# A change to a kernel

A Trainium2 kernel in Tile. Each change is traced through the code before it is run; then its result is given, and at the end why.

## The reference

~~~python
import jax, jax.numpy as jnp
from jax import lax
import numpy as np
D_MODEL = 1024
BATCH = 1
SEQ = 512
DEPTH = 2
N_META = 16
MIX_WIDTH = D_MODEL
ATTN_WIDTH = MIX_WIDTH // 2
CONV_WIDTH = MIX_WIDTH - ATTN_WIDTH
HEAD_DIM = 64
N_Q_HEADS = ATTN_WIDTH // HEAD_DIM
N_KV_HEADS = 2
GROUP = N_Q_HEADS // N_KV_HEADS
KV_WIDTH = N_KV_HEADS * HEAD_DIM
CONV_GROUPS = 8
CONV_K = 3
WINDOW = 128
BLOCK = 128
LEAD_PAD = BLOCK - N_META
ROPE_THETA = 500000.0
ROT_DIM = HEAD_DIM // 4
D_FF = 4 * D_MODEL
IN_WIDTH = ATTN_WIDTH + 2 * KV_WIDTH + 3 * CONV_WIDTH
EPS = 1e-6
kernel_name = 'hymba_swa_sink_shortconv_sandwich'
def rmsnorm(x, g):
    x32 = x.astype(jnp.float32)
    y = x32 * lax.rsqrt(jnp.mean(x32 * x32, axis=-1, keepdims=True) + EPS)
    return y.astype(x.dtype) * g.astype(x.dtype)
def rope_tables(n_pos):
    pos = jnp.arange(n_pos, dtype=jnp.float32)
    inv_freq = jnp.power(jnp.float32(ROPE_THETA), -jnp.arange(0, ROT_DIM, 2, dtype=jnp.float32) / ROT_DIM)
    ang = pos[:, None] * inv_freq[None, :]
    return jnp.cos(ang), jnp.sin(ang)
def partial_rope(t, cos, sin):
    half = ROT_DIM // 2
    t32 = t[..., :ROT_DIM].astype(jnp.float32)
    t1, t2 = t32[..., :half], t32[..., half:]
    c, s = cos[None, :, None, :], sin[None, :, None, :]
    rot = jnp.concatenate([t1 * c - t2 * s, t2 * c + t1 * s], axis=-1).astype(t.dtype)
    return jnp.concatenate([rot, t[..., ROT_DIM:]], axis=-1)
def sliding_window_gqa_sinks(q, k, v, sink):
    bsz, L = q.shape[0], q.shape[1]
    pad = ((0, 0), (LEAD_PAD, 0), (0, 0), (0, 0))
    q, k, v = jnp.pad(q, pad), jnp.pad(k, pad), jnp.pad(v, pad)
    Lp = L + LEAD_PAD
    nb = Lp // BLOCK
    qb = q.reshape(bsz, nb, BLOCK, N_KV_HEADS, GROUP, HEAD_DIM)
    def band(t):
        tb = t.reshape(bsz, nb, BLOCK, N_KV_HEADS, HEAD_DIM)
        prev = jnp.pad(tb, ((0, 0), (1, 0), (0, 0), (0, 0), (0, 0)))[:, :-1]
        return jnp.concatenate([prev, tb], axis=2)
    kw, vw = band(k), band(v)
    s = jnp.einsum('bnqhgd,bnkhd->bnhgqk', qb, kw,
                   preferred_element_type=jnp.float32) * (HEAD_DIM ** -0.5)
    blk = jnp.arange(nb)[:, None, None]
    qpos = blk * BLOCK + jnp.arange(BLOCK)[None, :, None]
    kpos = (blk - 1) * BLOCK + jnp.arange(2 * BLOCK)[None, None, :]
    mask = (kpos <= qpos) & (qpos - kpos < WINDOW) & (kpos >= LEAD_PAD)
    s = jnp.where(mask[None, :, None, None], s, -jnp.inf)
    sk = sink.astype(jnp.float32).reshape(1, 1, N_KV_HEADS, GROUP, 1, 1)
    m = jnp.maximum(jnp.max(s, axis=-1, keepdims=True), sk)
    e = jnp.exp(s - m)
    p = e / (jnp.sum(e, axis=-1, keepdims=True) + jnp.exp(sk - m))
    o = jnp.einsum('bnhgqk,bnkhd->bnqhgd', p.astype(v.dtype), vw)
    return o.reshape(bsz, Lp, N_Q_HEADS * HEAD_DIM)[:, LEAD_PAD:]
def short_gated_conv(b_gate, c_gate, h, w):
    u = c_gate * h
    y = lax.conv_general_dilated(u, w[:, None, :].astype(u.dtype), window_strides=(1,),
                                 padding=[(CONV_K - 1, 0)],
                                 dimension_numbers=('NWC', 'WIO', 'NWC'),
                                 feature_group_count=CONV_WIDTH)
    return b_gate * y
def setup_inputs(seed: int = 0) -> dict:
    key = jax.random.key(seed)
    ks = jax.random.split(key, 16)
    f32 = jnp.float32
    def nrm(k, shape, scale):
        return jax.random.normal(k, shape, f32) * scale
    def gain(k, shape):
        return 1.0 + 0.05 * jax.random.normal(k, shape, f32)
    return {
        'x': nrm(ks[0], (BATCH, SEQ, D_MODEL), 1.0),
        'meta_tokens': nrm(ks[1], (N_META, D_MODEL), 1.0),
        'mix_pre_g': gain(ks[2], (DEPTH, D_MODEL)),
        'w_in': nrm(ks[3], (DEPTH, D_MODEL, IN_WIDTH), D_MODEL ** -0.5),
        'conv_w': nrm(ks[4], (DEPTH, CONV_K, CONV_WIDTH), CONV_K ** -0.5),
        'sinks': nrm(ks[5], (DEPTH, N_Q_HEADS), 0.5),
        'attn_out_g': gain(ks[6], (DEPTH, ATTN_WIDTH)),
        'conv_out_g': gain(ks[7], (DEPTH, CONV_WIDTH)),
        'w_out': nrm(ks[8], (DEPTH, MIX_WIDTH, D_MODEL), MIX_WIDTH ** -0.5),
        'mix_post_g': gain(ks[9], (DEPTH, D_MODEL)),
        'mlp_pre_g': gain(ks[10], (DEPTH, D_MODEL)),
        'w_up': nrm(ks[11], (DEPTH, D_MODEL, D_FF), D_MODEL ** -0.5),
        'w_down': nrm(ks[12], (DEPTH, D_FF, D_MODEL), D_FF ** -0.5),
        'mlp_post_g': gain(ks[13], (DEPTH, D_MODEL)),
    }
def reference(x, meta_tokens, mix_pre_g, w_in, conv_w, sinks, attn_out_g, conv_out_g,
              w_out, mix_post_g, mlp_pre_g, w_up, w_down, mlp_post_g):
    bsz = x.shape[0]
    meta = jnp.broadcast_to(meta_tokens[None].astype(x.dtype), (bsz, N_META, D_MODEL))
    h = jnp.concatenate([meta, x], axis=1)
    L = h.shape[1]
    cos, sin = rope_tables(L)
    s_q = ATTN_WIDTH
    s_k = s_q + KV_WIDTH
    s_v = s_k + KV_WIDTH
    s_b = s_v + CONV_WIDTH
    s_c = s_b + CONV_WIDTH
    for l in range(DEPTH):
        a = rmsnorm(h, mix_pre_g[l])
        proj = a @ w_in[l]
        q = proj[..., :s_q].reshape(bsz, L, N_Q_HEADS, HEAD_DIM)
        k = proj[..., s_q:s_k].reshape(bsz, L, N_KV_HEADS, HEAD_DIM)
        v = proj[..., s_k:s_v].reshape(bsz, L, N_KV_HEADS, HEAD_DIM)
        b_gate = proj[..., s_v:s_b]
        c_gate = proj[..., s_b:s_c]
        hc = proj[..., s_c:]
        q = partial_rope(q, cos, sin)
        k = partial_rope(k, cos, sin)
        y_attn = sliding_window_gqa_sinks(q, k, v, sinks[l])
        y_conv = short_gated_conv(b_gate, c_gate, hc, conv_w[l])
        y = jnp.concatenate([rmsnorm(y_attn, attn_out_g[l]),
                             rmsnorm(y_conv, conv_out_g[l])], axis=-1)
        h = h + rmsnorm(y @ w_out[l], mix_post_g[l])
        a = rmsnorm(h, mlp_pre_g[l])
        f = jnp.square(jax.nn.relu(a @ w_up[l])) @ w_down[l]
        h = h + rmsnorm(f, mlp_post_g[l])
    return h[:, N_META:]
_drawn_inputs = setup_inputs
def setup_inputs(seed=0):
    import zlib
    import numpy as np
    out = dict(_drawn_inputs(seed))
    spreads = {}
    factors = {'sinks': 8.0}
    for name, (base, spread) in spreads.items():
        noise = np.random.default_rng([zlib.crc32(name.encode()), seed]).standard_normal(out[name].shape)
        drawn = base * np.exp(spread * noise) if base else spread * noise
        out[name] = __import__('jax').numpy.asarray(drawn.astype(out[name].dtype))
    for name, factor in factors.items():
        out[name] = (out[name] * factor).astype(out[name].dtype)
    return out
~~~

## The kernel

This version passes the check below. Lines that stand in the diff are not repeated here, as marked.

~~~python
from contextlib import ExitStack
import numpy as np
import concourse.bass as bass
from concourse import mybir
from concourse._compat import with_exitstack
F32 = mybir.dt.float32
F32R = mybir.dt.float32r
AF = mybir.ActivationFunctionType
ALU = mybir.AluOpType
AX = mybir.AxisListType
P = 128
D = 1024
KT = D // P
NM = 16
L = 528
LP = 640
PAD = 112
DFF = 4096
NCH = 4
WBUFS = 5
SLEAD = 0
PERIODS = [2, 2, 2, 2, 2, 2, 2, 2]
EPS = 1e-6
NEG = -1.0e30
RA = (0, 272)
RB = (272, 528)
XA = (16, 272)
G_PRE, G_ATT, G_CONV, G_POST, G_MPRE, G_MPOST, G_CW, G_N = 0, 8, 12, 16, 24, 32, 40, 52
@with_exitstack
def trunk_kernel(ctx, tc, xT, gains, sinkb, sinkm, rope, masks, maskm, ident_in, w_in, w_out, w_up, w_down, outT):
    nc = tc.nc
    ACT, DVE, POOL, PE = nc.scalar, nc.vector, nc.gpsimd, nc.tensor
    ACT.preload_act_table_set("natural_log_exp_and_others")
    cp = ctx.enter_context(tc.tile_pool(name="cp", bufs=1))
    wp = ctx.enter_context(tc.tile_pool(name="wp", bufs=1))
    tp = ctx.enter_context(tc.tile_pool(name="tp", bufs=1))
    pp = ctx.enter_context(tc.tile_pool(name="pp", bufs=8, space=bass.MemoryType.PSUM))
    def bank():
        return pp.tile([P, 512], F32, tag="ps", name="ps")
    def tmp(w=272):
        return tp.tile([P, 272], F32, tag="t", name="t", bufs=8)[:, :w]
    h = cp.tile([P, KT, L], F32, name="h")
    z = cp.tile([P, KT, L], F32, name="z")
    a_hi = cp.tile([P, KT, L], F32R, name="a_hi")
# ... lines 45 to 64 stand in the diff
    blocks = []
    for l in range(2):
        blocks += [("in", l, 512), ("in", l, 640)]
        blocks += [("q", l, j) for j in range(4)]
        for jp in range(2):
            for base in (1280, 1792, 768):
                blocks += [("in", l, base + 256 * jp + 128 * m) for m in range(2)]
        blocks += [("out", l, m) for m in range(8)]
        for c in range(NCH):
            blocks += [("up", l, 8 * c + m) for m in range(8)]
            blocks += [("down", l, (c, m)) for m in range(8)]
    prepared = []
    used = [0]
    def prep():
        if len(prepared) == len(blocks):
            return
        kind, l, sub = blocks[len(prepared)]
        raw = wp.tile([P, KT, P], F32, tag="wraw", name="wraw", bufs=2)
        hi = wp.tile([P, KT, P], F32R, tag="whi", name="whi", bufs=WBUFS)
        lo = wp.tile([P, KT, P], F32R, tag="wlo", name="wlo", bufs=WBUFS)
        dma = nc.sync.dma_start
        if kind == "in":
            dma(raw, w_in[l].rearrange("(k p) m -> p k m", p=P)[:, :, sub:sub + P])
        elif kind == "q":
            src = w_in[l].rearrange("(k p) m -> p k m", p=P)
            for g in range(2):
                c0 = 256 * g + 64 * sub
                dma(raw[:, :, 64 * g:64 * g + 64], src[:, :, c0:c0 + 64])
        elif kind == "out":
            col = slice(P * sub, P * sub + P)
            for g in range(2):
                dma(raw[g * 64:(g + 1) * 64, 0:4, :],
                    w_out[l, g * 256:(g + 1) * 256, col].rearrange("(j p) m -> p j m", p=64))
            dma(raw[:, 4:8, :], w_out[l, 512:1024, col].rearrange("(k p) m -> p k m", p=P))
        elif kind == "up":
            dma(raw, w_up[l].rearrange("(k p) m -> p k m", p=P)[:, :, P * sub:P * sub + P])
        else:
            c, m = sub
            dma(raw, w_down[l, c * 1024:(c + 1) * 1024, P * m:P * m + P].rearrange("(k p) m -> p k m", p=P))
        for i in range(2):
            ks = slice(4 * i, 4 * i + 4)
            ACT.activation(hi[:, ks, :], raw[:, ks, :], AF.Copy)
            DVE.tensor_tensor(lo[:, ks, :], raw[:, ks, :], hi[:, ks, :].bitcast(F32), ALU.subtract)
        prepared.append((hi, lo))
    def wtile():
        hi, lo = prepared[used[0]]
        used[0] += 1
        return hi, lo
    def mm3(ps, whi, wlo, ahi, alo, first, last):
        PE.matmul(ps, whi, ahi, start=first, stop=False)
        PE.matmul(ps, whi, alo, start=False, stop=False)
        PE.matmul(ps, wlo, ahi, start=False, stop=last)
    def mms(items, act, hooks={}):
        banks = [bank() for _ in items]
        for k in range(KT):
            ahi, alo = act(k)
            for (w, (t0, t1), _), ps in zip(items, banks):
                mm3(ps[:, :t1 - t0], w[0][:, k, :], w[1][:, k, :], ahi[:, t0:t1], alo[:, t0:t1], k == 0, k == KT - 1)
            if k in hooks:
                hooks[k]()
        return [lambda ev=ev, ps=ps, n=t1 - t0: ev(ps[:, :n]) for (_, (t0, t1), ev), ps in zip(items, banks)]
    def gemm(item, act):
        for ev in mms([item], act):
            ev()
    def act_a(k):
        return a_hi[:, k, :], a_lo[:, k, :]
    def act_f(k):
        return f_hi[:, k, :], f_lo[:, k, :]
    def act_y(k):
        s = k + 4 if k < 4 else k - 4
        return f_hi[:, s, :], f_lo[:, s, :]
    def meansq(acc, which):
        n = acc.shape[1]
        ps = bank()[:, :n]
        PE.matmul(ps, ones[:, which, :], acc, start=True, stop=True)
        return ps
    def chain(w, out):
        n = out.shape[1]
        ln, y0, t1 = tmp(n), tmp(n), tmp(n)
        ACT.activation(ln, w, AF.Ln, scale=-2.0, bias=epst)
        ACT.activation(y0, ln, AF.Exp, scale=-0.5)
        ACT.activation(t1, y0, AF.Square)
        DVE.scalar_tensor_tensor(t1, w, -0.5 * EPS, t1, ALU.add, ALU.mult)
# ... lines 148 to 153 stand in the diff
    def add_sq(name, first, src, r, eng=None):
        t0, t1 = r
        acc = accs[name][:, t0:t1]
        if first:
            ACT.activation(acc, src, AF.Square)
        else:
            sq = tmp(t1 - t0)
            ACT.activation(sq, src, AF.Square)
            (eng or DVE).tensor_tensor(acc, acc, sq, ALU.add)
    def split(hi, lo, src):
        ACT.activation(hi, src, AF.Copy)
        DVE.tensor_tensor(lo, src, hi.bitcast(F32), ALU.subtract)
    def pre_rstd(r):
        t0, t1 = r
        chain(meansq(accs["h"][:, t0:t1], 0), rt[:, t0:t1])
    class Post:
        def __init__(self, l, col, r, nxt):
            self.l, self.col, self.r, self.nxt = l, col, r, nxt
            self.late = None
        def start(self):
            t0, t1 = self.r
            self.s = stile(t1 - t0)
            chain(meansq(accs["z"][:, t0:t1], 0), self.s)
        def step(self, k):
            t0, t1 = self.r
            hk = h[:, k, t0:t1]
            t = tmp(t1 - t0)
            c = self.col + k
            DVE.scalar_tensor_tensor(t, z[:, k, t0:t1], gt[:, self.l, c:c + 1], self.s, ALU.mult, ALU.mult)
            DVE.tensor_tensor(hk, hk, t, ALU.add)
            if self.nxt is None:
                nc.sync.dma_start(outT.rearrange("(k p) t -> p k t", p=P)[:, k, t0 - NM:t1 - NM], hk)
                return
            l2, c2 = self.nxt
            g = gt[:, l2, c2 + k:c2 + k + 1]
            ACT.activation(a_hi[:, k, t0:t1], hk, AF.Copy, scale=g)
            add_sq("h", k == 0, hk, self.r, POOL)
            self.flush()
            def late():
                DVE.scalar_tensor_tensor(a_lo[:, k, t0:t1], hk, g, a_hi[:, k, t0:t1].bitcast(F32), ALU.mult, ALU.subtract)
            self.late = late
        def flush(self):
            if self.late:
                self.late()
            self.late = None
        def steps(self, i):
            self.step(2 * i)
            self.step(2 * i + 1)
            if i == 3:
                self.flush()
    ACT.dma_start(gt, gains)
    xv = xT.rearrange("(k p) t -> p k t", p=P)
    for k in range(0, KT, 2):
        ACT.dma_start(h[:, k:k + 2, :], xv[:, k:k + 2, :])
    POOL.memset(ones[:, 0, :], -0.5 / 1024)
    POOL.memset(ones[:, 1, :], -0.5 / 512)
    POOL.memset(epst, EPS)
    new_acc("h")
    prep()
    for k in range(KT):
        g = gt[:, 0, G_PRE + k:G_PRE + k + 1]
        ACT.activation(a_hi[:, k, :], h[:, k, :], AF.Copy, scale=g)
        DVE.scalar_tensor_tensor(a_lo[:, k, :], h[:, k, :], g, a_hi[:, k, :].bitcast(F32), ALU.mult, ALU.subtract)
        if k == 0:
            POOL.tensor_tensor(accs["h"], h[:, k, :], h[:, k, :], ALU.mult)
        else:
            for t0, t1 in (RA, RB):
                sq = tmp(t1 - t0)
                POOL.tensor_tensor(sq, h[:, k, t0:t1], h[:, k, t0:t1], ALU.mult)
                DVE.tensor_tensor(accs["h"][:, t0:t1], accs["h"][:, t0:t1], sq, ALU.add)
        if k in (1, 3, 5, 7):
            prep()
    POOL.dma_start(ident, ident_in)
    POOL.dma_start(sb, sinkb)
# ... lines 228 to 237 stand in the diff
        for m in range(4):
            gemm((w[m], rA, z_evac(4 + m, rA, add, True)), act)
        prep()
        pA, pB = post(rA), post(rB)
        for m in range(4):
            ev, = mms([(w[m], rB, z_evac(4 + m, rB, add, True))], act)
            if m == 0:
                pA.start()
            pA.steps(m)
            ev()
            prep()
        if nxt is None:
            pB.start()
# ... lines 251 to 270 stand in the diff
        t0, t1 = r
        def ev(ps):
            zz = z[:, m, t0:t1]
            if add:
                DVE.tensor_tensor(zz, zz, ps, ALU.add)
                if final:
                    add_sq("z", m == 0, zz, r)
            else:
                ACT.activation(zz, ps, AF.Copy)
                if final:
                    add_sq("z", m == 0, ps, r)
        return ev
    class Mixer:
        def __init__(self, l):
# ... lines 285 to 322 stand in the diff
            def ev(ps):
                vT = tp.tile([P, L + 2], F32, tag="u", name="u", bufs=2)
                pad = PAD if n == 0 else 0
                if pad:
                    POOL.memset(vT[:, :pad], 0.0)
                DVE.tensor_tensor(vT[:, pad:pad + t1 - t0], ps, rt[:, t0:t1], ALU.mult)
                b0, nb = (0, 3) if n == 0 else (3, 2)
                def later():
                    bk = bank()
                    for b in range(nb):
                        PE.transpose(bk[:, b * P:(b + 1) * P], vT[:, b * P:(b + 1) * P], ident)
                    split(v_hi[:, b0:b0 + nb, :], v_lo[:, b0:b0 + nb, :],
                          bk[:, :nb * P].rearrange("p (b c) -> p b c", b=nb))
                self.v_later.append(later)
# ... lines 337 to 389 stand in the diff
            plo = tp.tile([P, 512], F32R, tag="plo", name="plo", bufs=2)
            return phi[:, :n], plo[:, :n]
        def transp(i, g):
            S = sbufs.pop((i, g))
            pbufs[(i, g)] = []
            for kb in range(2):
                bk = bank()
                for j in range(4):
                    PE.transpose(bk[:, j * P:(j + 1) * P], S[:, j, kb * P:(kb + 1) * P], ident)
                phi, plo = pT(512)
                split(phi, plo, bk)
                pbufs[(i, g)].append((phi, plo))
        def attend(i, g):
            ybk = bank()
            for kb, (phi, plo) in enumerate(pbufs.pop((i, g))):
                mm3(ybk, v_hi[:, i + kb, :], v_lo[:, i + kb, :], phi, plo, kb == 0, kb == 1)
            q0 = NM + 128 * i
            rows = slice(g * 64, (g + 1) * 64)
# ... lines 408 to 419 stand in the diff
            bk = bank()
            for g in range(2):
                PE.transpose(bk[:, g * 64:(g + 1) * 64], S[:, g, :], ident[:64, :64])
            phi, plo = pT(P)
            split(phi, plo, bk[:, :P])
            pbufs["m"] = (phi, plo)
        def meta_attend():
            phi, plo = pbufs.pop("m")
            ybk = bank()
            mm3(ybk[:, :P], v_hi[:, 0, :], v_lo[:, 0, :], phi, plo, True, True)
            for g in range(2):
                rows = slice(g * 64, (g + 1) * 64)
                ACT.activation(yat[rows, 0:4, 0:NM], ybk[rows, rows].rearrange("p (j q) -> p j q", j=4), AF.Copy)
        us = {}
        def c_evac(j, r):
            t0, t1 = r
            def ev(ps):
                if j not in us:
                    us[j] = tp.tile([P, L + 2], F32, tag="u", name="u", bufs=2)
                    POOL.memset(us[j][:, 0:2], 0.0)
                DVE.tensor_tensor(us[j][:, 2 + t0:2 + t1], ps, r2[:, t0:t1], ALU.mult)
            return ev
        def h_evac(j, r):
            t0, t1 = r
            def ev(ps):
                u = us[j][:, 2 + t0:2 + t1]
                DVE.tensor_tensor(u, u, ps, ALU.mult)
            return ev
        def b_evac(j, r):
            t0, t1 = r
            def ev(ps):
# ... lines 451 to 478 stand in the diff
            for j in range(4):
                add_sq("a", j == 0, yat[:, j, t0:t1], r)
        def attn_norm(n):
# ... lines 482 to 491 stand in the diff
                if kind == "b" and jp == 1:
                    t = [t[0], t[2], t[1], t[3]]
                plan += t
# ... lines 495 to 514 stand in the diff
            if n == 3:
                put(pos + 1, lambda: attn_sums(xr[0]))
                put(pos + 2, attn_norm(0))
            if n == 7:
                put(pos + 1, lambda: attn_sums(RB))
# ... lines 520 to 535 stand in the diff
                f()
# ... lines 537 to 542 stand in the diff
        evs = mms([(w[m], xr[0], z_evac(m, xr[0], False, True)) for m in range(4)], act_y,
                  {1: attn_norm(1), 3: conv_norm(1)})
        for ev in evs:
            ev()
# ... lines 547 to 553 stand in the diff
            u, f = tmp(t1 - t0), tmp(t1 - t0)
            DVE.scalar_tensor_tensor(u, ps, 0.0, rt[:, t0:t1], ALU.max, ALU.mult)
            ACT.activation(f, u, AF.Square)
            split(f_hi[:, m, t0:t1], f_lo[:, m, t0:t1], f)
# ... lines 558 to 598 stand in the diff
    ang = (pos[None, :] * inv[:, None]).astype(np.float32)
    c, s = np.cos(ang).astype(np.float32), np.sin(ang).astype(np.float32)
    t = np.zeros((2, P, L), np.float32)
    t[0] = 1.0
    for b in (0, 64):
        t[0, b:b + 8], t[0, b + 8:b + 16] = c, c
        t[1, b:b + 8], t[1, b + 8:b + 16] = -s, s
    return t
# ... lines 607 to 617 stand in the diff
def kernel(**inputs):
    import concourse.bacc as _bacc
    import concourse.tile as _tile
    from concourse.bass_utils import run_bass_kernel_spmd as _run
    a = {k: np.asarray(v) for k, v in inputs.items()}
    xT = np.ascontiguousarray(np.concatenate([a["meta_tokens"], a["x"][0]], axis=0).T)
    att = a["attn_out_g"].reshape(2, 2, 4, 64).transpose(1, 3, 0, 2).reshape(P, 2, 4)
    cw = a["conv_w"].reshape(2, 3, 4, P).transpose(3, 0, 1, 2).reshape(P, 2, 12)
    gains = np.ascontiguousarray(np.concatenate(
        [_columns(a["mix_pre_g"]), att, _columns(a["conv_out_g"]), _columns(a["mix_post_g"]),
         _columns(a["mlp_pre_g"]), _columns(a["mlp_post_g"]), cw], axis=2))
    sinkb = np.ascontiguousarray(np.broadcast_to(a["sinks"][None], (P, 2, 8)))
    sinkm = np.ascontiguousarray(np.repeat(a["sinks"].reshape(2, 2, 4).transpose(2, 0, 1), NM, axis=0))
    masks, maskm = _masks()
    arrays = {
        "xT": xT, "gains": gains, "sinkb": sinkb, "sinkm": sinkm, "rope": _rope_tables(), "masks": masks,
        "maskm": maskm, "ident": np.eye(P, dtype=np.float32),
        "w_in": np.ascontiguousarray(a["w_in"]), "w_out": np.ascontiguousarray(a["w_out"]),
        "w_up": np.ascontiguousarray(a["w_up"]), "w_down": np.ascontiguousarray(a["w_down"]),
    }
    nc = _bacc.Bacc("TRN2", target_bir_lowering=False, num_devices=1)
    args = [nc.dram_tensor(f"in_{n}", v.shape, mybir.dt.from_np(v.dtype), kind="ExternalInput").ap()
            for n, v in arrays.items()]
    args.append(nc.dram_tensor("outT", (D, 512), F32, kind="ExternalOutput").ap())
    with _tile.TileContext(nc) as tc:
        trunk_kernel(tc, *args)
    r = _run(nc, [{f"in_{n}": v for n, v in arrays.items()}], core_ids=[0])
    return np.ascontiguousarray(r.results[0]["outT"].T)[None]
~~~

## The check

Each version is built for the chip and then run in the instruction-level simulator with its race detector on. The run must end, and the outputs must be finite and agree with the reference within bounds. A version can fail by a data race, a semaphore race, a deadlock, NaN or inf, wrong values, a read of memory that it has not written, or a refusal by the build. The simulator fills memory that was never written with NaN and refuses most reads of bytes that still belong to an earlier tile. Tile gives a tile its slot at its first write; tiles of one tag take their slots in the order in which the code first writes them, while other ready work may be reordered; a deadlock over slots is found when the kernel is built. The race detector takes semaphore waits and drains, with what follows from them, as order. Queue order serves between TensorE's matmuls and transposes, except in the row-tile case below; on another engine it does not order a compute instruction's write after an earlier compute instruction's read, whatever the distance. It also counts as data races, when nothing orders them, two engines on one PSUM bank and 32-partition quadrant, reads included; two matmuls from different row tiles of one tiling mode into one bank and quadrant; and two Pool instructions in which different Q7 cores both read or both write the same 16 partitions, the cores being counted from each operand's start partition. A wait on an engine's compute instruction covers its earlier compute instructions. Most reads of SBUF or PSUM bytes last written under another tensor's name are refused, padding included.

## Change 1, to the kernel above

~~~diff
--- before.py
+++ after.py
@@ -45,20 +45,19 @@
     a_lo = cp.tile([P, KT, L], F32R, name="a_lo")
     f_hi = cp.tile([P, KT, L], F32R, name="f_hi")
     f_lo = cp.tile([P, KT, L], F32R, name="f_lo")
-    k_hi = cp.tile([P, LP], F32R, name="k_hi")
-    k_lo = cp.tile([P, LP], F32R, name="k_lo")
+    k_hi = cp.tile([P, 2, LP], F32R, name="k_hi")
+    k_lo = cp.tile([P, 2, LP], F32R, name="k_lo")
     v_hi = cp.tile([P, 5, P], F32R, name="v_hi")
     v_lo = cp.tile([P, 5, P], F32R, name="v_lo")
-    sws = [cp.tile([P, 272], F32, name=f"sw{b}") for b in range(2)]
     gt = cp.tile([P, 2, G_N], F32, name="gt")
     sb = cp.tile([P, 2, 8], F32, name="sb")
     sm = cp.tile([64, 2, 2], F32, name="sm")
     rt = cp.tile([P, L], F32, name="rt")
-    ct, st = z[:, 6, :], z[:, 7, :]
+    ct, st, r2, sws = z[:, 4, :], z[:, 5, :], z[:, 7, :], (z[:, 6, :], z[:, 3, :])
     qm_hi = cp.tile([P, 64], F32R, name="qm_hi")
     qm_lo = cp.tile([P, 64], F32R, name="qm_lo")
-    mk = cp.tile([P, 2, 256], F32, name="mk")
-    mkm = cp.tile([64, P], F32, name="mkm")
+    mk = cp.tile([P, 256], F32, name="mk")
+    mkm = cp.tile([64, NM], F32, name="mkm")
     ident = cp.tile([P, P], F32, name="ident")
     ones = cp.tile([P, 2, P], F32, name="ones")
     epst = cp.tile([P, 1], F32, name="epst")
@@ -148,6 +147,10 @@
         DVE.scalar_tensor_tensor(out, t1, 1.5, y0, ALU.add, ALU.mult)
     def stile(n):
         return tp.tile([P, 272], F32, tag="s", name="s", bufs=2)[:, :n]
+    pend = []
+    def flush():
+        while pend:
+            pend.pop(0)()
     accs = {}
     def new_acc(name):
         accs[name] = tp.tile([P, L], F32, tag="acc", name="acc", bufs=2)
@@ -228,10 +231,8 @@
     POOL.dma_start(sm, sinkm)
     POOL.dma_start(mk, masks)
     POOL.dma_start(mkm, maskm)
-    POOL.memset(k_hi[:, :PAD].bitcast(F32), 0.0)
-    POOL.memset(k_lo[:, :PAD].bitcast(F32), 0.0)
-    for b in range(2):
-        POOL.memset(sws[b], 0.0)
+    POOL.memset(k_hi.bitcast(F32), 0.0)
+    POOL.memset(k_lo.bitcast(F32), 0.0)
     def boundary(l, act, add, post, nxt):
         rA, rB = xrange(l)
         w = [wtile() for _ in range(4)]
@@ -251,20 +252,24 @@
             for i in range(4):
                 pB.steps(i)
             return
-        w = [wtile() for _ in range(4)]
+        w = [wtile() for _ in range(3)]
         items, tables = nxt
-        evs = mms(items(w, 0), act_a, {1: pB.start})
-        pre_rstd(rA)
-        tables(0)
+        def rstd_a():
+            pre_rstd(rA)
+            tables(0)
+        evs = mms(items(w, 0), act_a, {1: pB.start, 5: rstd_a})
         for i in range(4):
             pB.steps(i)
-            evs[i]()
-        evs = mms(items(w, 1), act_a)
-        pre_rstd(rB)
-        tables(1)
-        for i in range(4):
-            evs[i]()
-            prep()
+        evB = mms(items(w, 1), act_a)
+        for ev in evs:
+            ev()
+        def rstd_b():
+            pre_rstd(rB)
+            tables(1)
+            for ev in evB:
+                ev()
+                prep()
+        return rstd_b
     def xrange(l):
         return (RA if l == 0 else XA, RB)
     def z_evac(m, r, add, final):
@@ -285,38 +290,38 @@
             self.l = l
             self.xr = xrange(l)
             self.v_later = []
-        def begin(self):
-            self.r2 = tp.tile([P, L], F32, tag="r2", name="r2", bufs=1)
             self.nsw = 0
         def tables(self, n):
             t0, t1 = (RA, RB)[n]
-            if n == 0:
-                self.begin()
             POOL.dma_start(ct[:, t0:t1], rope[0][:, t0:t1])
             POOL.dma_start(st[:, t0:t1], rope[1][:, t0:t1])
-            ACT.activation(self.r2[:, t0:t1], rt[:, t0:t1], AF.Square)
+            ACT.activation(r2[:, t0:t1], rt[:, t0:t1], AF.Square)
             POOL.tensor_tensor(ct[:, t0:t1], ct[:, t0:t1], rt[:, t0:t1], ALU.mult)
             POOL.tensor_tensor(st[:, t0:t1], st[:, t0:t1], rt[:, t0:t1], ALU.mult)
-        def rope_evac(self, hi, lo, r, meta=None):
+            for sw in sws:
+                POOL.memset(sw[:, t0:t1], 0.0)
+        def rope_evac(self, outs, r, meta=None):
             t0, t1 = r
             def ev(ps):
                 n = t1 - t0
                 raw = tmp(n)
                 ACT.activation(raw, ps, AF.Copy)
-                sw = sws[self.nsw % 2][:, :n]
+                sw = sws[self.nsw % 2][:, t0:t1]
                 self.nsw += 1
                 for b in (0, 64):
                     nc.sync.dma_start(sw[b:b + 8, :], raw[b + 8:b + 16, :])
                     nc.sync.dma_start(sw[b + 8:b + 16, :], raw[b:b + 8, :])
-                u = tmp(n)
-                POOL.tensor_tensor(u, sw, st[:, t0:t1], ALU.mult)
-                q = tmp(n)
-                DVE.tensor_tensor(q, raw, ct[:, t0:t1], ALU.mult)
-                DVE.tensor_tensor(q, q, u, ALU.add)
-                split(hi, lo, q)
-                if meta is not None:
-                    c = slice(meta * NM, (meta + 1) * NM)
-                    split(qm_hi[:, c], qm_lo[:, c], q[:, 0:NM])
+                def rest():
+                    u = tmp(n)
+                    POOL.tensor_tensor(u, sw, st[:, t0:t1], ALU.mult)
+                    DVE.tensor_tensor(raw, raw, ct[:, t0:t1], ALU.mult)
+                    DVE.tensor_tensor(raw, raw, u, ALU.add)
+                    for hi, lo, rows in outs:
+                        split(hi, lo, raw[rows])
+                    if meta is not None:
+                        c = slice(meta * NM, (meta + 1) * NM)
+                        split(qm_hi[:, c], qm_lo[:, c], raw[:, 0:NM])
+                pend.append(rest)
             return ev
         def v_evac(self, n):
             t0, t1 = (RA, RB)[n]
@@ -337,53 +342,62 @@
             return ev
         def k_evac(self, n):
             t0, t1 = (RA, RB)[n]
-            return self.rope_evac(k_hi[:, PAD + t0:PAD + t1], k_lo[:, PAD + t0:PAD + t1], (t0, t1))
+            outs = []
+            for g in range(2):
+                rows = slice(64 * g, 64 * g + 64)
+                outs.append((k_hi[rows, g, PAD + t0:PAD + t1], k_lo[rows, g, PAD + t0:PAD + t1], rows))
+            return self.rope_evac(outs, (t0, t1))
         def q_evac(self, j, n):
             t0, t1 = self.xr[n]
-            return self.rope_evac(f_hi[:, j, t0:t1], f_lo[:, j, t0:t1], (t0, t1), j if t0 == 0 else None)
+            return self.rope_evac([(f_hi[:, j, t0:t1], f_lo[:, j, t0:t1], slice(0, P))], (t0, t1), j if t0 == 0 else None)
         def items(self, w, n):
             r = (RA, RB)[n]
             return [(w[0], r, self.k_evac(n)), (w[1], r, self.v_evac(n)),
-                    (w[2], self.xr[n], self.q_evac(0, n)), (w[3], self.xr[n], self.q_evac(1, n))]
+                    (w[2], self.xr[n], self.q_evac(0, n))]
     def mixer(l, mx, mlp_first):
         ranges = (RA, RB)
         xr = xrange(l)
         new_acc("a")
         new_acc("c")
-        r2 = mx.r2
         yat = z
-        def softmax(S, nh, sink, rows):
-            mxt = tp.tile([P, 4], F32, tag="mx", name="mx", bufs=3)[:rows, :nh]
+        def softmax(S, nh, sink, rows, keys, mxt):
             ng = tp.tile([P, 4], F32, tag="ng", name="ng", bufs=3)[:rows, :nh]
             dn = tp.tile([P, 4], F32, tag="dn", name="dn", bufs=3)[:rows, :nh]
             se = tp.tile([P, 4], F32, tag="se", name="se", bufs=3)[:rows, :nh]
-            DVE.tensor_reduce(mxt, S, AX.X, ALU.max)
             DVE.tensor_tensor(mxt, mxt, sink, ALU.max)
             DVE.tensor_scalar(ng, mxt, -1.0, None, ALU.mult)
             DVE.tensor_tensor(se, sink, mxt, ALU.subtract)
             ACT.activation(se, se, AF.Exp)
             for i in range(nh):
-                ACT.activation(S[:, i, :], S[:, i, :], AF.Exp, bias=ng[:, i:i + 1], accum_out=dn[:, i:i + 1])
-            DVE.tensor_tensor(dn, dn, se, ALU.add)
-            DVE.reciprocal(dn, dn)
-            for i in range(nh):
-                DVE.tensor_scalar(S[:, i, :], S[:, i, :], dn[:, i:i + 1], None, ALU.mult)
+                ACT.activation(S[:, i, keys], S[:, i, keys], AF.Exp, bias=ng[:, i:i + 1], accum_out=dn[:, i:i + 1])
+            def rest():
+                DVE.tensor_tensor(dn, dn, se, ALU.add)
+                DVE.reciprocal(dn, dn)
+                for i in range(nh):
+                    DVE.tensor_scalar(S[:, i, keys], S[:, i, keys], dn[:, i:i + 1], None, ALU.mult)
+            pend.append(rest)
+        def masked(out, ps, mask, mxt):
+            DVE.tensor_tensor_reduce(out=out, in0=ps, in1=mask, scale=0.125, scalar=NEG, op0=ALU.add, op1=ALU.max,
+                                     accum_out=mxt)
         sbufs, pbufs = {}, {}
         def scores(i, g):
             S = tp.tile([P, 4, 256], F32, tag="S", name="S", bufs=2)
-            rows = slice(g * 64, (g + 1) * 64)
+            mxt = tp.tile([P, 4], F32, tag="mx", name="mx", bufs=3)
             q0 = NM + 128 * i
             ks = slice(128 * i, 128 * i + 256)
+            keys = slice(PAD if i == 0 else 0, 256)
+            if i == 0:
+                POOL.memset(S[:, :, :PAD], 0.0)
             for jp in range(2):
                 bk = bank()
                 for jj in range(2):
                     j = 2 * jp + jj
-                    mm3(bk[:, jj * 256:(jj + 1) * 256], f_hi[rows, j, q0:q0 + 128], f_lo[rows, j, q0:q0 + 128],
-                        k_hi[rows, ks], k_lo[rows, ks], True, True)
-                b = 1 if i == 0 else 0
-                DVE.scalar_tensor_tensor(S[:, 2 * jp:2 * jp + 2, :], bk.rearrange("p (a b) -> p a b", a=2), 0.125,
-                                         mk[:, b:b + 1, :].to_broadcast([P, 2, 256]), ALU.mult, ALU.add)
-            softmax(S, 4, sb[:, l, 4 * g:4 * g + 4], P)
+                    sc = bk[:, jj * 256:(jj + 1) * 256]
+                    mm3(sc, f_hi[:, j, q0:q0 + 128], f_lo[:, j, q0:q0 + 128], k_hi[:, g, ks], k_lo[:, g, ks], True, True)
+                for jj in range(2):
+                    j = 2 * jp + jj
+                    masked(S[:, j, keys], bk[:, jj * 256:(jj + 1) * 256][:, keys], mk[:, keys], mxt[:, j:j + 1])
+            softmax(S, 4, sb[:, l, 4 * g:4 * g + 4], P, keys, mxt)
             sbufs[(i, g)] = S
         def pT(n):
             phi = tp.tile([P, 512], F32R, tag="phi", name="phi", bufs=2)
@@ -408,12 +422,14 @@
             ACT.activation(yat[rows, 0:4, q0:q0 + 128], ybk[rows].rearrange("p (j q) -> p j q", j=4), AF.Copy)
         def meta_scores():
             S = stile(256)[:64].rearrange("p (a b) -> p a b", a=2)
+            mxt = tp.tile([P, 4], F32, tag="mx", name="mx", bufs=3)[:64, :2]
+            keys = slice(PAD, P)
+            POOL.memset(S[:, :, :PAD], 0.0)
             for g in range(2):
                 bk = bank()
-                rows = slice(g * 64, (g + 1) * 64)
-                mm3(bk[:64, 0:P], qm_hi[rows, :], qm_lo[rows, :], k_hi[rows, 0:P], k_lo[rows, 0:P], True, True)
-                DVE.scalar_tensor_tensor(S[:, g, :], bk[:64, 0:P], 0.125, mkm, ALU.mult, ALU.add)
-            softmax(S, 2, sm[:, l, :], 64)
+                mm3(bk[:64, 0:P], qm_hi, qm_lo, k_hi[:, g, 0:P], k_lo[:, g, 0:P], True, True)
+                masked(S[:, g, keys], bk[:64, keys], mkm, mxt[:, g:g + 1])
+            softmax(S, 2, sm[:, l, :], 64, keys, mxt)
             sbufs["m"] = S
         def meta_transp():
             S = sbufs.pop("m")
@@ -451,28 +467,38 @@
                 n = t1 - t0
                 w = [gt[:, l, G_CW + 4 * x + j:G_CW + 4 * x + j + 1] for x in range(3)]
                 u = us[j]
-                t = tmp(n)
+                t, t2, t3 = tmp(n), tmp(n), tmp(n)
                 ACT.activation(t, u[:, 2 + t0:2 + t1], AF.Copy, scale=w[2])
-                DVE.scalar_tensor_tensor(t, u[:, 1 + t0:1 + t1], w[1], t, ALU.mult, ALU.add)
-                DVE.scalar_tensor_tensor(t, u[:, t0:t1], w[0], t, ALU.mult, ALU.add)
+                ACT.activation(t2, u[:, 1 + t0:1 + t1], AF.Copy, scale=w[1])
+                POOL.tensor_tensor(t, t, t2, ALU.add)
+                ACT.activation(t3, u[:, t0:t1], AF.Copy, scale=w[0])
+                POOL.tensor_tensor(t, t, t3, ALU.add)
                 y = z[:, 4 + j, t0:t1]
                 DVE.tensor_tensor(y, t, ps, ALU.mult)
-                add_sq("c", j == 0, y, r)
+                add_sq("c", j == 0, y, r, POOL)
             return ev
         def group_norm(src, dst, name, col, r):
             t0, t1 = r
             def rest():
                 acc = accs[name][:, t0:t1]
                 s = stile(t1 - t0)
+                rr = rt[:, t0:t1]
                 if name == "c":
-                    DVE.tensor_tensor(acc, acc, r2[:, t0:t1], ALU.mult)
+                    DVE.tensor_tensor(acc, acc, rr, ALU.mult)
+                    DVE.tensor_tensor(acc, acc, rr, ALU.mult)
                 chain(meansq(acc, 1), s)
                 if name == "c":
-                    DVE.tensor_tensor(s, s, rt[:, t0:t1], ALU.mult)
+                    DVE.tensor_tensor(s, s, rr, ALU.mult)
+                late = None
                 for j in range(4):
                     y = tmp(t1 - t0)
                     DVE.scalar_tensor_tensor(y, z[:, src + j, t0:t1], gt[:, l, col + j:col + j + 1], s, ALU.mult, ALU.mult)
-                    split(f_hi[:, dst + j, t0:t1], f_lo[:, dst + j, t0:t1], y)
+                    hi, lo = f_hi[:, dst + j, t0:t1], f_lo[:, dst + j, t0:t1]
+                    ACT.activation(hi, y, AF.Copy)
+                    if late:
+                        late()
+                    late = lambda y=y, hi=hi, lo=lo: DVE.tensor_tensor(lo, y, hi.bitcast(F32), ALU.subtract)
+                late()
             return rest
         def attn_sums(r):
             t0, t1 = r
@@ -482,10 +508,7 @@
             return lambda: group_norm(0, 4, "a", G_ATT, xr[n])()
         def conv_norm(n):
             return lambda: group_norm(4, 0, "c", G_CONV, xr[n])()
-        work = []
-        def add(w, rs, evf, fin):
-            work.append((w, rs, evf, fin))
-        plan = [("q", 2, 0), ("q", 3, 0), ("q", 2, 1), ("q", 3, 1)]
+        plan = [("q", j, n) for n in range(2) for j in range(1, 4)]
         for jp in range(2):
             for kind in "chb":
                 t = [(kind, 2 * jp + m, n) for m in range(2) for n in range(2)]
@@ -495,20 +518,21 @@
         between = {}
         def put(i, *fs):
             between.setdefault(i, []).extend(fs)
-        put(0, *mx.v_later)
         order = [(i, g) for i in range(4) for g in range(2)]
         S = [lambda i=i, g=g: scores(i, g) for i, g in order]
         T = [lambda i=i, g=g: transp(i, g) for i, g in order]
         A = [lambda i=i, g=g: attend(i, g) for i, g in order]
-        at = 4 + SLEAD
-        sT = {}
+        put(0, mx.rstd_b)
+        put(1, mx.v_later[0])
+        put(2, lambda: mx.v_later[1]())
+        at = 6 + SLEAD
         put(at, S[0])
         put(at + 1, S[1])
         if l == 0:
-            put(at + 1, meta_scores)
-            put(at + 3, meta_transp)
-            put(at + 4, meta_attend)
-        pos = at + 2
+            put(at + 2, meta_scores)
+            put(at + 5, meta_transp)
+            put(at + 6, meta_attend)
+        pos = at + 3
         for n in range(8):
             put(pos, T[n])
             put(pos + 1, A[n])
@@ -520,16 +544,19 @@
             if n + 2 < 8:
                 put(pos + 1, S[n + 2])
             pos += PERIODS[n]
-        put(26, conv_norm(0))
+        put(len(plan) - 2, conv_norm(0))
         tiles = {}
-        seen = {}
         for i, (kind, j, n) in enumerate(plan):
             if (kind, j) not in tiles:
                 tiles[(kind, j)] = wtile()
             r = (xr if kind in "qb" else ranges)[n]
             ev = {"q": lambda: mx.q_evac(j, n), "c": lambda: c_evac(j, r), "h": lambda: h_evac(j, r),
                   "b": lambda: b_evac(j, r)}[kind]()
+            waiting = pend[:]
+            pend.clear()
             gemm((tiles[(kind, j)], r, ev), act_a)
+            for f in waiting:
+                f()
             if n == 1:
                 prep()
             for f in between.pop(i, []):
@@ -537,6 +564,7 @@
         for i in sorted(between):
             for f in between[i]:
                 f()
+        flush()
         new_acc("z")
         new_acc("h")
         w = [wtile() for _ in range(4)]
@@ -547,7 +575,7 @@
         for ev in mms([(w[m], xr[1], z_evac(m, xr[1], False, True)) for m in range(4)], act_y):
             ev()
             prep()
-        boundary(l, act_y, False, lambda r: Post(l, G_POST, r, (l, G_MPRE)), mlp_first)
+        return boundary(l, act_y, False, lambda r: Post(l, G_POST, r, (l, G_MPRE)), mlp_first)
     def f_evac(m, r):
         t0, t1 = r
         def ev(ps):
@@ -558,41 +586,45 @@
         return ev
     def mlp_items(l):
         xr = xrange(l)
-        return (lambda w, n: [(w[m], xr[n], f_evac(m, xr[n])) for m in range(4)]), (lambda n: None)
-    def mlp(l, nxt, first):
+        return (lambda w, n: [(w[m], xr[n], f_evac(m, xr[n])) for m in range(3)]), (lambda n: None)
+    def mlp(l, nxt, first, rstd_b):
         xr = xrange(l)
-        def one(evac, act):
+        def one(evac, act, hook=None):
             w = wtile()
             for r in xr:
                 gemm((w, r, evac(r)), act)
+                if hook:
+                    hook()
+                    hook = None
             prep()
         for c in range(NCH):
-            for m in range(4 if c == 0 else 0, 8):
-                one(lambda r: f_evac(m, r), act_a)
+            for m in range(3 if c == 0 else 0, 8):
+                one(lambda r: f_evac(m, r), act_a, rstd_b if (c, m) == (0, 3) else None)
             last = c == NCH - 1
             if last:
                 new_acc("z")
                 new_acc("h")
             for m in range(4 if last else 8):
                 one(lambda r: z_evac(m, r, c > 0, last), act_f)
-        boundary(l, act_f, True, lambda r: Post(l, G_MPOST, r, nxt), first)
+        return boundary(l, act_f, True, lambda r: Post(l, G_MPOST, r, nxt), first)
     m0, m1 = Mixer(0), Mixer(1)
-    w = [wtile() for _ in range(4)]
+    w = [wtile() for _ in range(3)]
     it = [m0.items(w, n) for n in range(2)]
     evs = [mms([it[0][i], it[1][i]], act_a) for i in range(2)]
     for n in range(2):
         pre_rstd((RA, RB)[n])
         m0.tables(n)
-    for i in range(4):
-        if i >= 2:
+    for i in range(3):
+        if i == 2:
             evs.append(mms([it[0][i], it[1][i]], act_a))
         for ev in evs[i]:
             ev()
         prep()
-    mixer(0, m0, mlp_items(0))
-    mlp(0, (1, G_PRE), (m1.items, m1.tables))
-    mixer(1, m1, mlp_items(1))
-    mlp(1, None, None)
+    m0.rstd_b = lambda: None
+    rb = mixer(0, m0, mlp_items(0))
+    m1.rstd_b = mlp(0, (1, G_PRE), (m1.items, m1.tables), rb)
+    rb = mixer(1, m1, mlp_items(1))
+    mlp(1, None, None, rb)
 def _rope_tables():
     pos = np.arange(L, dtype=np.float32)
     inv = np.power(np.float32(500000.0), -np.arange(0, 16, 2, dtype=np.float32) / np.float32(16))
@@ -607,11 +639,9 @@
 def _masks():
     i = np.arange(P)[:, None]
     j = np.arange(256)[None, :]
-    ok = (j <= i + P) & (j > i)
-    m = np.stack([np.where(ok, 0.0, NEG), np.where(ok & (j >= PAD), 0.0, NEG)], axis=1).astype(np.float32)
+    m = np.where((j <= i + P) & (j > i), 0.0, NEG).astype(np.float32)
     t = (np.arange(64) % NM)[:, None]
-    p = np.arange(P)[None, :]
-    mm = np.where((p >= PAD) & (p <= PAD + t), 0.0, NEG).astype(np.float32)
+    mm = np.where(np.arange(NM)[None, :] <= t, 0.0, NEG).astype(np.float32)
     return m, mm
 def _columns(v):
     return v.reshape(v.shape[0], -1, P).transpose(2, 0, 1)
~~~

### Trace

1. Hunks in the diff's order:
   - `k_hi`/`k_lo` become [P, 2, LP]. The `sws` tiles go; `ct, st, r2, sws` become slices 4, 5, 7, (6, 3) of `z`. `mk` and `mkm` shrink.
   - A global list `pend` and `flush()` are added.
   - The memsets of `k_hi`/`k_lo` cover everything.
   - `boundary` uses 3 weight tiles, runs `rstd_a` at hook 5, evacuates RA after the RB matmuls and returns `rstd_b`.
   - `tables` memsets both `sws` slices. `rope_evac` defers its tail `rest` into `pend`.
   - `k_evac` writes each head's rows into plane g.
   - `softmax` defers its tail; `masked` uses `tensor_tensor_reduce`.
   - `scores` and the meta functions use all 128 rows, with `keys` slices.
   - `b_evac`, `group_norm`, the plan (30 entries), the `between` positions, the plan loop, the MLP hook and the start-up change.

2. Space. Per partition, `k_hi`+`k_lo` grow by 2 × 2560 = 5120 B. Removed are `sws` 2 × 1088, `mk` 1024, `mkm` 448 and `r2` 2112, together 5760 B. The net change is −640 B, so space is not at issue.

3. Weight slots. At start-up 5 blocks are prepared, 3 used, then 3 more prepared: 8/3. The plan uses 15 tiles with 15 preps at `if n == 1`: 23/18, and the old code had 9/4, then 14, also 23/18. In `boundary` after the mixer, `w` is 26..28. Block 29 is read by `one` at m=3, and the `rstd_b` preps 32, 33, 34 replace 27, 28, 29. Block 29 still has its RB matmul to come, but that matmul waits on none of these preps, only on its bank and activations. After `mlp(0)`, with U the index of that boundary's first weight tile, preps U+11..U+13 replace U+6..U+8, while q1 and q2 (U+7, U+8) have RB gemms to come that need nothing from the blocked preps. No cycle appears.

4. PSUM banks. `mms(items(w,0))` holds 3, hooks 1 and 5 take one short-lived bank each, and `evB` takes 3. Before `rstd_b` runs, 3 stay held and each gemm or `meansq` adds one. Eight suffice.

5. Are `z` slices free when reused? `tables(0)` runs in `rstd_a` after all `pA.steps`, and writes only RA columns; `pB` reads RB columns of `z`. `tables(1)` runs in `rstd_b`, after `pB.steps`. `b_evac` writes z[:,4] and z[:,5] from plan index 14, after the last rope tail at index 6. `r2` (z[:,7]) is last read by the jp=1 `c_evac` at 18..21 and overwritten at b, j=3, from 27. z[:,3] is written by `attend` from index 10. All of this is in program order, which Tile tracks.

6. Accumulators, 2 slots. Does `new_acc("a")`/`("c")` displace "h" before `rstd_b` reads it? First writes of "c" (index 14) and "a" (16) come after `put(0, mx.rstd_b)`, so "h" is still alive.

7. Now the deferred rope. `sw = sws[self.nsw % 2][:, t0:t1]` is filled by DMA inside `ev`; the read `POOL.tensor_tensor(u, sw, st[:, t0:t1], ALU.mult)` sits in `rest`. How many `ev`s can run before a `rest`? `pend` is drained in just two places: the plan loop, through `waiting`, after its gemm; and `flush()` after the plan. `rope_evac` drains nothing.

8. Start-up trips, layer 0 (xr = RA, RB), from `for ev in evs[i]: ev()`:
   - i=0: K n0 has nsw 0, sws[0] columns 0:272; K n1 has nsw 1, sws[1] columns 272:528.
   - i=1: the V evacuations, no rope.
   - i=2: Q0 n0 has nsw 2, sws[0] columns 0:272 again; Q0 n1 has nsw 3, sws[1] columns 272:528 again.
   No `rest` has run; `pend` holds four closures. The rows written, `sw[b:b + 8]` and `sw[b + 8:b + 16]` for b 0 and 64, are the same for all.

9. Plan index 0, q1 n0: `waiting = pend[:]` takes the four, then `gemm` runs its own `ev` first (nsw 4), which DMAs Q1's halves into sws[0] columns 0:272 once more. After that `for f in waiting: f()` runs. K n0's tail multiplies sin by Q1's swapped halves, as does Q0 n0's. K n1's tail reads Q0's halves in sws[1] RB. `raw` is right for each, since every `tmp()` is its own tile; the sin part is not.

10. Could a dependency repair this? Tile orders by access as traced. The three DMA writes precede the K tail's read in program order, so the read waits for the last write. There is no race, and no slot rotation is involved, because `sws` are fixed slices of `z`.

11. Middle trip: index 1 (layer 0) drains q1 n0 on sws[0] while q2 n0 fills sws[1]; alternation is enough there. Only the backlog breaks. Layer 1 repeats it: K n0 nsw 0 on sws[0] RA, Q0 n0 nsw 1 on sws[1] XA, then q1 n0 nsw 2 on sws[0] columns 16:272 before K n0's tail.

12. Size: K's rotated 16 of 64 dimensions receive q·sin instead of k·sin, at nearly every position in layer 0. The unscaled q and k projections are independent and of similar size, so scores shift by order one, far beyond rounding.

13. Anything earlier or stricter? Temporaries: at most five raws plus two or three working tiles of 8 at start-up. For `softmax`, S[0] is scored at index 6, its tail runs at 7, and T[0] is at 9; S[1] runs at 7, tail at 8, T[1] at 11. Meta scores are at 8, tail at 9, transpose at 11. S[2] at 10 follows T[0]'s last read.

14. Uninitialised reads: the other rows of `sw` come from the `tables` memset; S columns 0:112 come from POOL; `k_hi`'s other-head rows are zeroed and never rewritten. `masked` has one PSUM input and an SBUF mask, within VectorE's one-PSUM-input rule in the Trainium skill's PSUM page. The skill gives no further rule on `tensor_tensor_reduce`. Values stay finite, since the wrong halves are ordinary projections.

15. Weighing: the two-buffer `sws` overwritten before deferred tails is certain on every schedule and yields finite wrong K and Q. No build, slot or race fault was found ahead of it. The forecast is wrong values.

Verdict before the run: it gives wrong values (chance of passing: 4 in 100).

### Result

The version gave wrong values.

~~~text
output 0 (1, 512, 1024): relative error 2.030e-01 (under 2e-2 is asked for); farthest at (0, 184, 269): 0.10600697994232178 for 2.7414369583129883
~~~

## Trying a fix

Steps 7 to 9 and 11 found this fault. The 2.030e-01 is the relative error of the output, against the asked 2e-2; K and Q0 tails read refilled `sws` halves. A repair must drain `pend` before either buffer is refilled in the same columns, at start-up and ahead of the plan loop.

~~~diff
--- before.py
+++ after.py
@@ -546,4 +546,5 @@
             pos += PERIODS[n]
         put(len(plan) - 2, conv_norm(0))
+        flush()
         tiles = {}
         for i, (kind, j, n) in enumerate(plan):
@@ -620,4 +621,5 @@
         for ev in evs[i]:
             ev()
+        flush()
         prep()
     m0.rstd_b = lambda: None
~~~

At start-up each pair of tails now runs before the next pair of fills. Layer 1's K n0 and Q0 n0 tails run before q1 n0. Later, `rstd_b` fills only RB columns while q1 n0 waits on RA columns, and the plan keeps one tail waiting on the other buffer. No tile is added and temporaries are released earlier. The remaining risk is a second value fault hidden by the first, such as the meaning of `tensor_tensor_reduce`; the run should pass. Chance of passing: 88 in 100.

The patched version passed the check.

The pass confirms the patched order, not each `flush()` alone; it was not run on a chip. It cures the fault: no fill precedes a tail waiting on those bytes. It gives up deferring the start-up tails, and layer 1's first K and Q0 tails, past a gemm. "must drain `pend`" is too strong: enough buffers would also do. "keeps one tail waiting" fails at layer 1's index 1, where three wait, none on `sws[1]` columns 16:272.

## Why change 1 failed

A deferred tail finds its own halves only if no later fill of the same `sws` slice and columns stands before it in program order. The rule comes from the code: Tile orders accesses as written, so the wrong order is kept on a chip, and it would be harmed too (not run). The original kernel read `sw` inside the same `ev`, before the next fill was issued.

The trace in hindsight. The forecast was right, for the right cause. Step 8 (four fills, no `rest`) with step 9 (q1's fill before the drain) decided it. Recounted: 5120 B added and 5760 B freed, −640 B net; 8/3 and 23/18 for the weight tiles; 30 plan entries, with the last rope tail at index 6 and `r2`'s slice rewritten from 27. Step 12's size of the score shift was an estimate, which 2.030e-01 against 2e-2 supports. Steps 3, 4 and 13, on slots and banks, named no fault; the patched version keeps the weight preps and the order of the softmax tails, so its pass leaves no open fault there.

To carry over. When the read of a rotating buffer is moved into a deferred closure, count for each closure the fills of the same bytes that stand between its own fill and its read, start-up and layer change included: there must be none, however many buffers rotate.
